# A change to a kernel

A Trainium2 kernel in raw Bass. Each change is traced through the code before it is run; then its result is given, and at the end why.

## The inputs

From the reference program:

~~~python
D_MODEL = 2048
BATCH = 1
SEQ = 256
DEPTH = 1
MLA_HEADS = 8
QK_NOPE = 128
QK_ROPE = 64
V_HEAD = 128
Q_LORA = 512
KV_LORA = 512
ROPE_THETA = 10000.0
SWA_Q_HEADS = 16
SWA_KV_HEADS = 2
SWA_GROUP = SWA_Q_HEADS // SWA_KV_HEADS
SWA_HEAD_DIM = 64
WINDOW = 128
BLOCK = 128
REL_BUCKETS = 32
REL_MAX_DIST = 128
MLP_HIDDEN = 4 * D_MODEL
EPS = 1e-6
MLA_WIDTH = MLA_HEADS * V_HEAD
SWA_WIDTH = SWA_Q_HEADS * SWA_HEAD_DIM
MIX_WIDTH = MLA_WIDTH + SWA_WIDTH
SWA_KV_WIDTH = SWA_KV_HEADS * SWA_HEAD_DIM
IN_WIDTH = Q_LORA + KV_LORA + QK_ROPE + SWA_WIDTH + 2 * SWA_KV_WIDTH
IN_SPLIT_POINTS = (
    Q_LORA,
    Q_LORA + KV_LORA,
    Q_LORA + KV_LORA + QK_ROPE,
    Q_LORA + KV_LORA + QK_ROPE + SWA_WIDTH,
    Q_LORA + KV_LORA + QK_ROPE + SWA_WIDTH + SWA_KV_WIDTH,
)
N_MEM = 256
D_MIX = D_MODEL
D_DELTA = D_MIX // 2
D_CONV = D_MIX - D_DELTA
DN_HEADS = 8
DN_HEAD_DIM = D_DELTA // DN_HEADS
DN_CONV_W = 4
DN_CHUNK = 64
CF_CONV_W = 31
XA_HEADS = 4
def setup_inputs(seed=0):
    out = dict(first_inputs(seed))
    for name, value in second_inputs(seed + 1).items():
        if name != "x":
            out[name + "_2"] = value
    return out
def setup_inputs(seed=0):
    import zlib
    import numpy as np
    out = dict(_drawn_inputs(seed))
    spreads = {}
    factors = {'q_a_norm': 6.762,
     'kv_a_norm': 4.733,
     'sinks': 5.742,
     'norm_mix_g_2': 3.559,
     'dn_norm_g_2': 8.0,
     'cf_dw_b_2': 3.141,
     'cf_ln_g_2': 19.651,
     'cf_ln_b_2': 19.602,
     'norm_xa_g_2': 8.0,
     'norm_mem_g_2': 8.0,
     'norm_mlp_g_2': 12.626,
     'norm_final_g_2': 8.004}
    for name, (base, spread) in spreads.items():
        noise = np.random.default_rng([zlib.crc32(name.encode()), seed]).standard_normal(out[name].shape)
        drawn = base * np.exp(spread * noise) if base else spread * noise
        out[name] = __import__('jax').numpy.asarray(drawn.astype(out[name].dtype))
    for name, factor in factors.items():
        out[name] = (out[name] * factor).astype(out[name].dtype)
    return out
~~~

## The kernel

This version passes the check below. Parts that the changes do not touch are left out, as marked.

~~~python
from contextlib import ExitStack
import numpy as np
import concourse.bass as bass
from concourse import mybir
P = 128
F32 = mybir.dt.float32
F32R = mybir.dt.float32r
BF16 = mybir.dt.bfloat16
I32 = mybir.dt.int32
ALU = mybir.AluOpType
ACT = mybir.ActivationFunctionType
AX = mybir.AxisListType.X
ADD, SUB, MUL, MAX, MIN = ALU.add, ALU.subtract, ALU.mult, ALU.max, ALU.min
# ... lines 14 to 16 left out
D = 2048
KT = D // P
# ... lines 19 to 23 left out
NW = 3
NR = 4
LEVELS = (1, 2, 4, 8, 16, 32, 64)
CONST_COLS = {}
def constants():
    i = np.arange(P)[:, None]
    j = np.arange(P)[None, :]
    bounds = [0] + list(range(1, 17)) + [int(np.ceil(16 * 2.0 ** (3 * t / 16))) for t in range(1, 16)] + [3e38]
# ... lines 32 to 54 left out
class Queue:
    def __init__(self, prog, name):
        self.prog, self.name, self.ops, self.seen = prog, name, [], {}
    def do(self, fn, waits=(), sig=None, inc=1):
        for w in flat(waits):
            name, value = w
            if self.seen.get(name, 0) < value:
                self.seen[name] = value
                self.ops.append((None, name, value))
        tok = None
        if sig is not None:
            assert self.prog.owner.setdefault(sig, self.name) == self.name
            self.prog.count[sig] = self.prog.count.get(sig, 0) + inc
            tok = (sig, self.prog.count[sig])
        self.ops.append((fn, sig, inc))
        return tok
def flat(ws):
# ... lines 72 to 76 left out
    for w in ws:
        yield from flat(w)
# ... lines 79 to 102 left out
class Stage:
    def __init__(self, p, name):
        self.p, self.name = p, name
    def act(self, out, in_, func, *w, **kw):
        return self.p.act.do(lambda e: e.activation(out, in_, func, **kw), w, self.name + "_a")
    def tt(self, out, a, b, op, *w):
        return self.p.dve.do(lambda e: e.tensor_tensor(out, a, b, op), w, self.name + "_v")
    def ptt(self, out, a, b, op, *w):
        return self.p.pool.do(lambda e: e.tensor_tensor(out, a, b, op), w, self.name + "_g")
    def ts(self, out, a, s1, op0, *w, s2=None, op1=None):
        if op1 is None:
            return self.p.dve.do(lambda e: e.tensor_scalar(out, a, s1, None, op0), w, self.name + "_v")
        return self.p.dve.do(lambda e: e.tensor_scalar(out, a, s1, s2, op0, op1), w, self.name + "_v")
    def stt(self, out, a, s, b, op0, op1, *w, accum_out=None):
        return self.p.dve.do(lambda e: e.scalar_tensor_tensor(out, a, s, b, op0, op1, accum_out=accum_out),
                             w, self.name + "_v")
    def red(self, out, a, op, *w):
        return self.p.dve.do(lambda e: e.tensor_reduce(out, a, AX, op), w, self.name + "_v")
    def copy(self, out, a, *w):
        return self.p.dve.do(lambda e: e.tensor_copy(out, a), w, self.name + "_v")
    def pred(self, out, mask, data, *w):
        return self.p.dve.do(lambda e: e.copy_predicated(out, mask, data), w, self.name + "_v")
    def recip(self, out, a, *w):
        return self.p.dve.do(lambda e: e.reciprocal(out, a), w, self.name + "_v")
    def vset(self, out, c, *w):
        return self.p.dve.do(lambda e: e.memset(out, c), w, self.name + "_v")
    def mm(self, out, l, r, *w, start=True, stop=True, sig=True):
        return self.p.pe.do(lambda e: e.matmul(out, l, r, start=start, stop=stop), w,
                            self.name + "_t" if sig else None)
    def tr(self, out, a, ident, *w, sig=True):
        return self.p.pe.do(lambda e: e.transpose(out, a, ident), w, self.name + "_t" if sig else None)
class Banks:
    def __init__(self, aps):
        self.aps, self.ready = aps, [(i, []) for i in range(len(aps))]
    def get(self):
        i, toks = self.ready.pop(0)
        return i, self.aps[i], toks
    def free(self, i, *toks):
        self.ready.append((i, list(toks)))
def rr(*gens):
    gens = list(gens)
    while gens:
        for g in list(gens):
            if next(g, "end") == "end":
                gens.remove(g)
        yield
# ... lines 149 to 157 stand in the diff
    at = [base]
    def place(name, shape, dt, offset=None):
        n = int(np.prod(shape[1:])) * (2 if dt == BF16 else 4)
# ... lines 161 to 165 left out
    Wt, _ = place("Wt", [P, NW, 2048], F32)
    WH, _ = place("WH", [P, NR, 1024], F32R)
    WL, _ = place("WL", [P, NR, 1024], F32R)
    XT, xt0 = place("XT", [P, 2, KT, 256], F32R)
    HT, ht0 = place("HT", [P, 2, KT, 256], F32R)
    H, h0 = place("H", [P, 2, D], F32)
    ncc = A["consts"].shape[1]
    CST, _ = place("CST", [P, ncc], F32)
    COL1, _ = place("COL1", [P, 128], F32)
    COL2, _ = place("COL2", [P, 3], F32)
    DNW, _ = place("DNW", [P, 96], F32)
    CFW, _ = place("CFW", [P, 248], F32)
    IDB, _ = place("IDB", [P, P], BF16)
    RBB, _ = place("RBB", [P, 3, 64], BF16)
    SINK, _ = place("SINK", [P, 16], F32)
    ALOG, _ = place("ALOG", [P, 16], F32)
    CS, _ = place("CS", [P, 2, 2, 32], F32)
    SM, _ = place("SM", [P, 576], F32)
    JK, _ = place("JK", [P, 512], F32)
# ... lines 185 to 191 left out
    def arena(name, shape, off, dt=F32):
        return place(name, shape, dt, ar0 + off)[0]
# ... lines 194 to 205 left out
    def dma(q, o, i, *w, sig):
        return q.do(lambda e: e.dma_start(o, i), w, sig, 16)
    plan, order = [], []
    def add_gemm(key, W, kts, chunks, segs=None):
# ... lines 210 to 213 left out
        for ci, ka, kb in segs:
# ... lines 215 to 217 left out
            c0, w = chunks[ci]
            for k0 in range(kts[0] + ka, kts[0] + kb, 4):
                plan.append((W, k0, c0, w))
# ... lines 221 to 225 left out
    bg = []
    def pump():
        for g in list(bg):
            if next(g, "end") == "end":
                bg.remove(g)
    def finish_bg():
        while bg:
            pump()
    def load(i):
        if i >= len(plan):
            return
        W, k0, c0, w = plan[i]
        src = W[k0 * P:(k0 + 4) * P, c0:c0 + w].rearrange("(t p) n -> p t n", p=P)
        dst = Wt[:, i % NW, 0:4 * w].rearrange("p (t n) -> p t n", t=4)
        if i < NW:
            for h in range(2):
                load_tok[(i, h)] = dma(p.sync, dst[:, 2 * h:2 * h + 2, :], src[:, 2 * h:2 * h + 2, :],
                                       sig=f"wfirst{i}{h}")
            return
        t = dma(p.sync, dst, src, split_tok[2 * (i - NW) + 1], sig=f"wload{i % NW}")
        load_tok[(i, 0)] = load_tok[(i, 1)] = t
    def split_to(n):
        while state["split"] <= min(n, 2 * len(plan) - 1):
# ... lines 249 to 254 left out
            a = st_w.act(hi, src, ACT.Copy, load_tok[(slot, h)], free)
# ... lines 256 to 260 left out
    def gemm(key, X, xtok, evac):
# ... lines 262 to 265 left out
        for ci, ka, kb, first, last_seg in segs:
            c0, w = chunks[ci]
# ... lines 268 to 272 left out
            for k2 in range(ka, kb, 2):
# ... lines 274 to 276 left out
                for kt in (k2, k2 + 1):
                    while xtok[kt] is None:
                        assert bg
# ... lines 280 to 294 left out
            if last_seg:
                gfree[gs] = evac(ci, c0, w, [G[gs][tb][:, 0:w] for tb in range(2)], tok)
# ... lines 297 to 305 left out
    add_gemm("w_out", A["w_out"], (0, KT), cols(0, D),
             [(0, 8, 16), (1, 8, 16), (0, 0, 8), (1, 0, 8), (2, 0, 16), (3, 0, 16)])
    def plan_mlp(tag, up, down):
        add_gemm(tag + "u0", up, (0, KT), up_chunks[0])
        for e in range(8):
            if e < 7:
                add_gemm(f"{tag}u{e + 1}", up, (0, KT), up_chunks[e + 1])
            add_gemm(f"{tag}d{e}", down, (8 * e, 8 * e + 8), cols(0, D))
# ... lines 314 to 316 left out
    add_gemm("xk", A["xa_wk_2"], (0, KT), cols(0, D))
# ... lines 318 to 394 left out
    def gen_prep():
        yield from gen_loads()
# ... lines 397 to 422 left out
    def newton(st, r, x, t, scale, *w):
        a = st.ts(x, x, scale, MUL, w, s2=EPS, op1=ADD)
        b = st.stt(t, r, -0.5, r, MUL, MUL, w)
        b = st.tt(t, t, x, MUL, a, b)
        return st.stt(r, t, 1.5, r, ADD, MUL, b)
    jk = [None]
    def rsqrt_of(st, rs, ss, lv, scale, *w):
        a = st.act(lv, ss, ACT.Ln, w, t_c, scale=scale, bias=cst("eps"))
        a = st.act(rs, lv, ACT.Exp, a, scale=-0.5)
        return newton(st, rs, ss, lv, scale, a)
    def square_sum(st, src, dst, *w):
        jk[0] = st.act(JK[:, 0:src.shape[-1]], src, ACT.Square, w, jk[0], accum_out=dst)
        return jk[0]
    class Norm:
        def __init__(self, name, src, kts, gain, dst, done, row_gain=None, squared=False):
            self.st, self.src, self.kts, self.gain, self.dst, self.done = Stage(p, name), src, kts, gain, dst, done
            self.n, self.row_gain, self.squared = kts // 4, row_gain, squared
            self.sums = [small(2 * self.n).rearrange("p (b c) -> p b c", b=2) for _ in range(1 + (row_gain is not None))]
            self.ss, self.lv, self.rs, self.r1 = (small(2) for _ in range(4))
            self.sq, self.seen, self.tok = [], 0, None
        def chunk(self, c, toks, dfree=None):
            st, src = self.st, [self.src(tb, c) for tb in range(2)]
            while not gains(self.gain):
                yield
            t_gain = gains(self.gain)
            if self.row_gain is not None:
                row, t_row = self.row_gain
                for tb in range(2):
                    a = square_sum(st, src[tb], self.sums[1][:, tb, c:c + 1], toks[tb])
                    self.sq.append(a)
                    toks[tb] = st.tt(src[tb], src[tb], row[:, c * 512:(c + 1) * 512], MUL, toks[tb], a, t_row)
            for pr in range(2):
                bi, bk, bf = banks.get()
                for q in range(2):
                    for tb in range(2):
                        o = (2 * pr + q) * P
                        t = st.tr(bk[:, q * 256 + tb * P:q * 256 + (tb + 1) * P], src[tb][:, o:o + P], ident, toks[tb],
                                  bf, t_c, sig=(q == 1 and tb == 1))
                k0 = 4 * c + 2 * pr
                for kt in (k0, k0 + 1):
                    h = st.act(self.dst(0, kt), bk[:, (kt - k0) * 256:(kt - k0 + 1) * 256], ACT.Copy, t, dfree, t_gain,
                               scale=g1(self.gain, kt))
                for kt in (k0, k0 + 1):
                    self.done[kt] = st.stt(self.dst(1, kt), bk[:, (kt - k0) * 256:(kt - k0 + 1) * 256],
                                           g1(self.gain, kt), self.dst(0, kt).bitcast(F32), MUL, SUB, h, dfree, t_gain)
                banks.free(bi, self.done[k0 + 1], h)
                if pr == 0:
                    yield
            for tb in range(2):
                self.sq.append(square_sum(st, src[tb], self.sums[0][:, tb, c:c + 1], toks[tb]))
            self.seen += 1
            if self.seen == self.n:
                yield
                self.tok = self.scale()
            yield
        def scale(self):
            st, scale = self.st, 1.0 / (self.kts * P)
            if self.row_gain is not None:
                a = st.red(self.ss, self.sums[1], ADD, self.sq)
                b = rsqrt_of(st, self.r1, self.ss, self.lv, scale, a)
                a = st.red(self.ss, self.sums[0], ADD, b)
                for _ in range(2):
                    a = st.tt(self.ss, self.ss, self.r1, MUL, a)
                a = rsqrt_of(st, self.rs, self.ss, self.lv, scale, a)
                return st.tt(self.rs, self.rs, self.r1, MUL, a)
            a = st.red(self.ss, self.sums[0], ADD, self.sq)
            a = rsqrt_of(st, self.rs, self.ss, self.lv, scale, a)
            if self.squared:
                a = st.tt(self.r1, self.rs, self.rs, MUL, a)
            return a
        def ready(self):
            while self.tok is None:
                assert bg
                pump()
            return self.tok
    def h_chunk(tb, c):
        return H[:, tb, c * 512:(c + 1) * 512]
# ... lines 500 to 503 left out
    def split2(st, hi, lo, src, *w):
        a = st.act(hi, src, ACT.Copy, *w)
# ... lines 506 to 508 left out
    turn_in = chain(*(n_in.chunk(c, [t_x[c], t_x[c]]) for c in range(4)))
# ... lines 510 to 512 left out
    bg.append(turn_in)
# ... lines 514 to 527 left out
    def gen_angles():
        st = Stage(p, "rope0")
        ang, n, nh, nl, r, c = (RT[:, i // 2, (i % 2) * 128:(i % 2) * 128 + 64].rearrange("p (b k) -> p b k", b=2)
                                for i in range(6))
        for tb in range(2):
            a = st.ts(ang[:, tb, :], cst("inv"), PF[:, tb:tb + 1], MUL, t_pf, t_c, t_c2)
        a = st.ts(n, ang, float(1.0 / TWO_PI), MUL, a, s2=MAGIC, op1=ADD)
        a = st.ts(n, n, MAGIC, SUB, a)
        a = st.ts(nh, n, 1.0 / 4096.0, MUL, a, s2=MAGIC, op1=ADD)
        a = st.ts(nh, nh, MAGIC, SUB, a, s2=4096.0, op1=MUL)
        a = st.tt(nl, n, nh, SUB, a)
        yield
        src = ang
        for cc in (C1, C2, C3):
            for part in (nh, nl):
                a = st.stt(r, part, -cc, src, MUL, ADD, a)
                src = r
        a = st.ts(r, r, 3.1415925, MIN, a, s2=-3.1415925, op1=MAX)
        b = st.ts(c, r, float(np.pi / 2), ADD, a)
        d = st.ts(ang, c, float(np.pi), ALU.is_gt, b, s2=-float(TWO_PI), op1=MUL)
        d = st.tt(c, c, ang, ADD, d)
        d = st.ts(c, c, 3.1415925, MIN, d, s2=-3.1415925, op1=MAX)
        st.act(CS[:, 1, :, :], r, ACT.Sin, a)
        t_cs[0] = st.act(CS[:, 0, :, :], c, ACT.Sin, d)
        p.act.do(lambda e: e.preload_act_table_set("natural_log_exp_and_others"))
# ... lines 553 to 559 stand in the diff
        c = st.ts(TMP[:, 0, :], PF[:, 130:258], -1.0, MUL, s2=PF[:, 1:2], op1=ADD)
        b = st.pred(ND[:, 1, :], cst("ge").bitcast(I32), TMP[:, 0, :], b, c, t_c2)
        a = st.ts(ND[:, :, :], ND[:, :, :], 0.0, MAX, a, b)
        yield
# ... lines 564 to 566 left out
        def above(k, *w):
            blk, hf = todo[k]
            nd = ND[:, blk, hf * 64:hf * 64 + 64].unsqueeze(2).to_broadcast([P, 64, 33])
            thr = cst("bounds").unsqueeze(1).to_broadcast([P, 64, 33])
            return st.tt(CC[:, :, :], nd, thr, ALU.is_ge, a, w)
        def onehot(c, free):
            return st.tt(OH[:, :, :], CC[:, :, 0:32], CC[:, :, 1:33], SUB, c, free)
        c = above(0)
# ... lines 575 to 580 stand in the diff
                bi, bk, bf = banks.get()
                bb = bk.bitcast(BF16)
                for g in range(8):
                    k0 = (g2 * 8 + g) * 4
                    t = st.tr(bb[:, g * P:(g + 1) * P], OH[:, k0:k0 + 4, :].rearrange("p k j -> p (k j)"),
                              IDB[:, :], o, bf, t_idb, sig=(g == 7))
                e = st.act(OHT[:, g2, :], bb, ACT.Copy, t, oht_free)
# ... lines 588 to 593 left out
            for g2 in range(2):
# ... lines 595 to 604 left out
                if blk == 0:
                    e = st.tt(dst, src, cst("negq")[:, k0:k0 + 32].unsqueeze(2).to_broadcast([P, 32, 16]), ADD, t)
                else:
                    e = st.act(dst, src, ACT.Copy, t)
# ... lines 609 to 615 left out
    def ev_win(ci, c0, w, acc, tok):
        st = Stage(p, "evwin")
        res = []
        ci = (ci + 2) % 5
        for tb in range(2):
            dst = PC[:, tb, c0:c0 + w] if ci < 2 else PS[:, tb, c0 - 1024:c0 - 1024 + w]
            pre = n_in.ready()
            e = (st.act(dst, acc[tb], ACT.Copy, tok, pre, scale=n_in.rs[:, 0:1]) if tb == 0
                 else st.ts(dst, acc[tb], n_in.rs[:, 1:2], MUL, tok, pre))
# ... lines 625 to 631 stand in the diff
                lambda part, kt, o=4 * ci: CT[:, part, o + kt, :], tok_c[ci])
           for ci, nm in enumerate(("q_a_norm", "kv_a_norm"))]
    Q = inht("Q", [P, 2, 1536], 0)
# ... lines 635 to 645 left out
    def rope(x1, x2, nh, *w):
        c, sn = (CS[:, i, :, :].unsqueeze(2).to_broadcast([P, 2, nh, 32]) for i in range(2))
# ... lines 648 to 651 left out
        return st2.tt(x2, t[2], t[3], ADD, a)
    def gen_swa():
        st = st3
        while (4, 1) not in tok_p or n_in.tok is None:
            yield
        hfree = [tok_x, n_in.sq]
        kr = PS[:, :, 0:64].unsqueeze(2)
# ... lines 659 to 661 left out
        for tb in range(2):
# ... lines 663 to 667 left out
        for tb in range(2):
            for g in range(2):
                src = PS[:, tb, 1088 + 64 * g:1152 + 64 * g].unsqueeze(1).to_broadcast([P, 2, 64])
# ... lines 671 to 676 left out
        t_k = st.act(KTD[:, :, :].rearrange("p g t -> p (g t)"), bk, ACT.Copy, t, hfree)
# ... lines 678 to 680 left out
        for pr in range(4):
# ... lines 682 to 687 left out
            t_q[pr] = st.act(QST[:, 2 * pr:2 * pr + 2, :].rearrange("p a t -> p (a t)"), bk, ACT.Copy, t, hfree)
# ... lines 689 to 691 left out
        for _ in rr(swa_heads(0, t_q, t_k), swa_heads(1, t_q, t_k)):
            yield
        t_swa[0] = [tok_y[13], tok_y[15]]
    def swa_heads(par, t_q, t_k):
        st = Stage(p, f"swa{par}")
        mx, ms, es, sm_, rd = (small(8) for _ in range(5))
        s_free = pt_free = t_free = None
        PTS = PTS2[par]
        spare = [t_cols, t_rbb, t_pf, t_col0, t_bias[0], [n_in.sq, tok_x]]
        if par:
            for _ in range(4):
# ... lines 703 to 705 left out
        for hg in (par, par + 2):
            g = hg // 2
            ready = []
            for i in range(4):
# ... lines 710 to 716 left out
                a = st.stt(sb[:, 0, i, :], bk[:, 0:128], 0.125, BIAS[:, h, 0, :], MUL, ADD, t, spare, s_free)
                b = st.stt(sb[:, 1, i, :], bk[:, 128:256], 0.125, BIAS[:, h, 1, :], MUL, ADD)
                c = st.stt(TMP[:, par, :], bk[:, 256:384], 0.125, BIAS[:, h, 1, :], MUL, ADD, t_free)
# ... lines 720 to 724 left out
            sk = SINK[:, 4 * hg:4 * hg + 4].unsqueeze(1).to_broadcast([P, 2, 4])
# ... lines 726 to 729 left out
            b = st.ts(mx, mx, -1.0, MUL, a)
# ... lines 731 to 734 left out
                e1.append(st.act(v[:, i, :], v[:, i, :], ACT.Exp, b, bias=mx[:, i:i + 1], accum_out=sm_[:, i:i + 1]))
                if i % 4 == 3:
                    yield
# ... lines 738 to 743 stand in the diff
                bi, bk, bf = banks.get()
                for i in range(4):
                    t = st.tr(bk[:, i * P:(i + 1) * P], sb[:, tb, i, :], ident, n, bf, sig=(i == 3))
                for i in range(2):
                    bv = bk[:, 256 * i:256 * i + 256].rearrange("p (h q) -> p h q", h=2)
                    if tb == 0:
                        ev.append(st.act(PTS[i][:, :, 0, :], bv, ACT.Copy, t, pt_free, spare))
                    else:
                        for j, mk in ((1, "gt"), (2, "le")):
                            ev.append(st.tt(PTS[i][:, :, j, :], bv, cst(mk).unsqueeze(1).to_broadcast([P, 2, P]), MUL, t,
# ... lines 754 to 782 left out
    def ev_tok(key):
        st = Stage(p, "ev" + key)
        c, isq = int(key[-1]), key[0] == "q"
        dst, norm = (Q, n_c[0]) if isq else (KV, n_c[1])
        def evac(ci, c0, w, acc, tok):
            res = []
# ... lines 789 to 791 left out
            for tb in range(2):
                d = dst[:, tb, c0:c0 + w]
                res.append(st.act(d, acc[tb], ACT.Copy, w_, scale=norm.rs[:, 0:1]) if tb == 0
                           else st.ts(d, acc[tb], norm.rs[:, 1:2], MUL, w_))
            (tok_q if isq else tok_kv)[c] = res
            if isq:
                bg.insert(0, gen_rope(c))
            return res
# ... lines 800 to 807 left out
    def gen_mla(h):
        st = Stage(p, f"mla{h % 6}")
        u = h % 6
        B = HB[u]
        mx, nm, sm_, rd = (small(2) for _ in range(4))
# ... lines 813 to 816 left out
        last = [t_swa[0], n_c[0].tok, n_c[1].tok, tok_c, hb_free[u]]
        tq, tkv = [tok_q[(192 * h) // 512], tok_q[hq]], tok_kv[h // 2]
        bi, bk, bf = banks.get()
        for tb in range(2):
            st.tr(bk[:, tb * P:(tb + 1) * P], Q[:, tb, 192 * h:192 * h + 128], ident, bf, tq, sig=False)
        for tb in range(2):
            t = st.tr(bk[0:64, 256 + tb * P:256 + (tb + 1) * P], Q[:, tb, 192 * h + 128:192 * h + 192], ident,
                      t_rope[hq], sig=(tb == 1))
        e1 = st.act(B["QN"][:, :], bk[:, 0:256], ACT.Copy, t, last)
        e3 = st.act(B["QR"][0:64, :], bk[0:64, 256:512], ACT.Copy, t, last)
        banks.free(bi, e3)
        bi, bk, bf = banks.get()
        for tb in range(2):
# ... lines 830 to 839 left out
        a = st.stt(pp[:, 0:128], bk[:, 0:128], SC, cst("negq"), MUL, ADD, t, last)
        b = st.stt(pp[:, 128:384], bk[:, 128:384], SC, CST[:, a0:a0 + 256], MUL, ADD)
# ... lines 842 to 844 left out
        c = st.ts(nm, mx, -1.0, MUL, a, b)
# ... lines 846 to 850 left out
        a = st.ts(pp[:, 0:128], pp[:, 0:128], rd[:, 0:1], MUL, c)
        b = st.ts(pp[:, 128:384], pp[:, 128:384], rd[:, 1:2], MUL, c)
# ... lines 853 to 856 left out
        e = st.act(B["PT"][:, :], bk[:, 0:384], ACT.Copy, t, last)
# ... lines 858 to 867 left out
    bg.append(chain(gen_prep(), gen_bias(), gen_swa()))
    t_win[0] = gemm("w_in", xt, tok_x, ev_win)
    for key in QKV:
        if key == "q2":
            bg.extend(gen_mla(i) for i in range(8))
# ... lines 873 to 876 left out
    t_hx = dma(p.sync, H[:, :, :], x_v, t_swa[0], sig="ld_x")
    def ev_h(name, norm=None, scaled=None):
        st = Stage(p, name)
        def evac(ci, c0, w, acc, tok):
            res = []
            for tb in range(2):
                d = H[:, tb, c0:c0 + w]
                if scaled is None:
                    res.append(st.tt(d, d, acc[tb], ADD, tok, t_hx))
                else:
                    res.append(st.stt(d, d, scaled.r1[:, tb:tb + 1], acc[tb], MUL, ADD, tok, scaled.tok))
            if norm is not None:
                bg.append(norm.chunk(ci, list(res)))
            return res
# ... lines 891 to 896 left out
    def mlp(tag, norm, X, HB_, ev_last):
# ... lines 898 to 902 left out
        st = Stage(p, f"hid{tag}")
# ... lines 904 to 906 left out
        def turn(u, e, ci, toks, free):
            b = e % 2
            for pr in range(2):
                bi, bk, bf = banks.get()
                for i in range(2):
                    for tb in range(2):
                        c = (2 * pr + i) * P
                        t = st.tr(bk[:, i * 256 + tb * P:i * 256 + (tb + 1) * P], U2[:, u, tb, c:c + P], ident, toks,
# ... lines 915 to 922 left out
        def ev_up(e):
            free = hid_free[e % 2]
            tok_hid[e % 2][:] = [None] * 8
            def evac(ci, c0, w, acc, tok):
                u = n[0] % 3
                n[0] += 1
                toks, res = [], []
                for tb in range(2):
                    r = st.act(U[:, u, tb, :], acc[tb], ACT.Relu, tok, u_free[u], norm.ready(),
                               scale=norm.r1[:, tb:tb + 1])
                    s = st.stt(U2[:, u, tb, :], acc[tb], 0.0, U[:, u, tb, :], MAX, MUL, r, u_free[u])
                    toks.append(s)
                    res.append(s)
                bg.append(turn(u, e, ci, toks, free))
                return res
# ... lines 938 to 946 left out
    MEM = arena("MEM", [P, 2, D], 40960)
    FN = arena("FN", [P, D], 0)
    m_v = A["mem_2"].rearrange("a (b p) n -> p (a b) n", p=P)
    t_fn = dma(p.sync, FN[:, :], A["final_norm"].partition_broadcast(P), t_wo, sig="ld_fn")
    t_mem = dma(p.sync, MEM[:, :, :], m_v, t_wo, sig="ld_mem")
# ... lines 952 to 956 left out
    bg.append(chain(*(n_mem.chunk(c, [t_mem, t_mem], t_hid) for c in range(4))))
# ... lines 958 to 960 left out
    AC = arena("AC", [P, 8, 256], 21504)
# ... lines 962 to 974 left out
    LNA = arena("LNA", [P, 8, 256], 8256)
    LNR = arena("LNR", [P, 256], 58368)
    KVS = arena("KVS", [P, 2, 512], 29696)
# ... lines 978 to 981 left out
    tok_k, tok_qn, tok_v = [None, None], [None, None], [None, None]
    t_zz, t_ba = [], []
    qa_free, qe_free = [None, None], [None, None]
# ... lines 985 to 991 stand in the diff
        yield
        o = GA[:, :, c * 512:(c + 1) * 512]
        g = stm.tt(o, o, QE2[:, :, :], MUL, a, t_ga[(c, 0)], t_ga[(c, 1)])
        free["ge"] = free["qe2"] = g
        yield
        for pr in range(2):
# ... lines 998 to 1004 left out
            a = stm.act(CP[:, ct:ct + 2, 30:286], bk.rearrange("p (c t) -> p c t", c=2), ACT.Copy, t, t_pad)
# ... lines 1006 to 1009 left out
    def conv31():
        cb = g_at("cf_dw_b_2")
        for c in range(8):
            t_conv[c] = stc.ts(AC[:, c, :], CP[:, c, 0:256], CFW[:, c:c + 1], MUL, t_cp, memx, t_cols,
                               s2=COL1[:, cb + c:cb + c + 1], op1=ADD)
        yield
        left, u_free, k = None, [None, None], 0
        def add(u, g, a):
            cs = slice(4 * g, 4 * g + 4)
            u_free[u] = stc.tt(AC[:, cs, :], AC[:, cs, :], PRD[u][:, :, :], ADD, a, t_conv[cs])
            t_conv[cs] = [u_free[u]] * 4
        for j in range(1, 31):
            for g in range(2):
                u = k % 2
                k += 1
                a = [stc.act(PRD[u][:, i, :], CP[:, 4 * g + i, j:j + 256], ACT.Copy, t_cp, u_free[u], t_cols,
                             scale=CFW[:, 8 * j + 4 * g + i:8 * j + 4 * g + i + 1]) for i in range(4)]
# ... lines 1027 to 1030 left out
                for _ in range(pace[0]):
                    yield
        add(*left)
        yield
    def g_at(name):
        return gcol[name]
    def qkv(kind, c, e, n):
# ... lines 1038 to 1043 stand in the diff
                for tb in range(2):
                    o = (2 * pr + i) * P
                    t = st.tr(bk[:, i * 256 + tb * P:i * 256 + (tb + 1) * P], QB[:, tb, o:o + P], ident, bf, e,
                              sig=(i == 1 and tb == 1))
            a = st.act(QC[:, 2 * pr:2 * pr + 2, 3:259], bk.rearrange("p (c t) -> p c t", c=2), ACT.Copy, t,
# ... lines 1049 to 1053 left out
        for j in range(4):
            for i in range(4):
                w = DNW[:, j * 24 + "qkv".index(kind) * 8 + 4 * c + i:][:, 0:1]
                if j == 0:
                    tk[i] = st.act(A_[:, i, :], QC[:, i, 0:256], ACT.Copy, a, qa_free[u], free["ge"], t_cols, scale=w)
                else:
                    tk[i] = st.stt(A_[:, i, :], QC[:, i, j:j + 256], w, A_[:, i, :], MUL, ADD, tk[i])
            yield
        free["qc"] = tk[3]
        qa, qe = (t[:, :, :].rearrange("p c t -> p (c t)") for t in (A_, E_))
        a = yield from sigm_steps(st, qe, qa, tk, qe_free[v], free["qe2"], memx)
        yield
# ... lines 1066 to 1071 stand in the diff
                    t = st.tr(bk[:, i * P:(i + 1) * P], A_[:, i, tb * P:(tb + 1) * P], ident, bf, a, sig=(i == 3))
                w = st.act(VT[:, tb, 4 * c:4 * c + 4, :].rearrange("p h d -> p (h d)"), bk, ACT.Copy, t, memx, qe_free)
                banks.free(bi, w)
            tok_v[c] = w
# ... lines 1076 to 1088 left out
        d = st.act(qe, qe, ACT.Exp, d, scale=-0.5)
        yield
        dst = (KTn if kind == "k" else QTn)[:, 4 * c:4 * c + 4, :].rearrange("p c t -> p (c t)")
        r = st.stt(dst, qa, 1.0 if kind == "k" else float(128.0 ** -0.5), qe, MUL, MUL, d, memx)
# ... lines 1093 to 1099 left out
    def ev_mix(ci, c0, w, acc, tok):
        res = []
# ... lines 1102 to 1104 left out
        def put(tb, o, x, *w):
            return (stm.act(o, x, ACT.Copy, w, scale=n_mix.rs[:, 0:1]) if tb == 0
                    else stm.ts(o, x, n_mix.rs[:, 1:2], MUL, w))
        for tb in range(2):
# ... lines 1109 to 1115 left out
            else:
                z0 = c0 - 3072
# ... lines 1118 to 1123 left out
            res.append(r)
        t_mx[ci] = res
        if ci == 2:
            bg.append(gate(2, 0))
# ... lines 1128 to 1134 stand in the diff
            bg.append(qkv(*qkv_at[ci], res, ci - 4))
        return res
    def memx_all():
        n_mem.ready()
        return memx, n_mem.tok
    def start_conv():
        t = stm.vset(QC[:, :, 0:3], 0.0, free["qc"])
        t_pad2[0] = t
        bg.append(chain(conv31(), gen_ln()))
        yield
    kx, vx = (nc.dram_tensor(n, [2 * P, D], F32).ap().rearrange("(b p) n -> p b n", p=P) for n in ("kx", "vx"))
    def gates():
        st = Stage(p, "gates")
        v = [small(16).rearrange("p (b h) -> p b h", b=2) for _ in range(5)]
        be, x, nx, gv, gl = v
        a = st.ts(be, BA[:, :, 0:8], LOW, MAX, t_ba)
        dt = ALOG[:, 8:16].unsqueeze(1).to_broadcast([P, 2, 8])
        b = st.tt(x, BA[:, :, 8:16], dt, ADD, t_late)
        b = st.ts(nx, x, -1.0, MUL, b)
        b = st.tt(nx, nx, x, MAX, b)
        yield
        a = st.act(be, be, ACT.Exp, a, scale=-1.0)
        b = st.act(nx, nx, ACT.Exp, b, scale=-1.0)
# ... lines 1158 to 1160 left out
        a = st.ts(be, be, 1.0, ADD, a)
        t_be = st.recip(be, be, a)
        a = st.stt(x, x, 0.0, nx, MAX, ADD, b)
        t_g = st.stt(gv, x, -1.0, gl[:, 0:1, :].to_broadcast([P, 2, 8]), MUL, MUL, a, c)
# ... lines 1165 to 1168 left out
        gc, eg, nbeg = (small(16).rearrange("p (b h) -> p b h", b=2) for _ in range(3))
# ... lines 1170 to 1174 left out
        n = st.stt(nbeg, be, -1.0, eg, MUL, MUL, e, t_be)
        GT.update(be=be, gv=gv, gc=gc, eg=eg, nbeg=nbeg)
        t_gt.extend([a, e, n])
        yield
    def gen_ln():
        st = Stage(p, "cln")
        fl = lambda t: t[:, :, :].rearrange("p c t -> p (c t)")
        bi, bk, bf = banks.get()
        for c in range(8):
            t = st.mm(bk[:, 0:256], cst("mean"), AC[:, c, :], t_conv[c], bf, start=(c == 0), stop=(c == 7))
        a = st.tt(AC[:, :, :], AC[:, :, :], bk[:, 0:256].unsqueeze(1).to_broadcast([P, 8, 256]), SUB, t)
        banks.free(bi, a)
        yield
        b = st.act(fl(LNA), fl(AC), ACT.Square, a)
        yield
        bi, bk, bf = banks.get()
        for c in range(8):
            t = st.mm(bk[:, 0:256], cst("mean"), LNA[:, c, :], b, bf, start=(c == 0), stop=(c == 7))
        a = st.ts(LNA[:, 0, :], bk[:, 0:256], 1.0, MUL, t, s2=EPS, op1=ADD)
        banks.free(bi, a)
        yield
        b = st.act(LNR[:, :], LNA[:, 0, :], ACT.Ln, a)
        b = st.act(LNR[:, :], LNR[:, :], ACT.Exp, b, scale=-0.5)
# ... lines 1198 to 1211 stand in the diff
            ev.append(e)
        yield
# ... lines 1214 to 1219 stand in the diff
        for c in range(2):
            hl.append(st.act(HT[:, 0, 8 + 4 * c:12 + 4 * c, :], LNA[:, 4 * c:4 * c + 4, :], ACT.Copy, ev[c], t_xs))
        yield
        for c in range(2):
            a = st.tt(HT[:, 1, 8 + 4 * c:12 + 4 * c, :], LNA[:, 4 * c:4 * c + 4, :],
# ... lines 1225 to 1229 left out
    def gen_delta():
        st = Stage(p, "delta")
        be, gv, gc, eg, nbeg = (GT[n] for n in ("be", "gv", "gc", "eg", "nbeg"))
# ... lines 1233 to 1235 left out
        prev = [t_mixg, t_gt, tok_k, tok_qn, tok_v, qa_free, qe_free]
        def h3(bk):
            return bk.rearrange("p (h c) -> p h c", h=4)
        def bc(v, n=8):
            return v.unsqueeze(2).to_broadcast([P, n, P])
        def mk(name, n=8):
            return cst(name).unsqueeze(1).to_broadcast([P, n, P])
        def decay(b, *w):
            return st.tt(M[:, :, :], bc(gv[:, b, :]), mk("le"), MUL, w)
        a = decay(0, prev)
        for b in range(2):
# ... lines 1247 to 1249 left out
            for hb in range(2):
                bi, bk, bf = banks.get()
                t = st.mm(bk, cst("ones"), M[:, 4 * hb:4 * hb + 4, :].rearrange("p h c -> p (h c)"), a, bf)
                ev.append(st.tt(DT[:, 4 * hb:4 * hb + 4, :], h3(bk), bc(gc[:, b, 4 * hb:4 * hb + 4], 4), SUB, t, prev))
# ... lines 1254 to 1256 left out
            c = st.tt(DT[:, :, :], DT[:, :, :], mk("negt"), ADD, ev)
# ... lines 1258 to 1261 left out
            for hb in range(2):
                bi, bk, bf = banks.get()
                t = st.mm(bk, cst("ones"), M[:, 4 * hb:4 * hb + 4, :].rearrange("p h c -> p (h c)"), a, bf)
                ev.append(st.tt(AT[:, 4 * hb:4 * hb + 4, :], h3(bk), DT[:, 4 * hb:4 * hb + 4, :], MUL, t, t_dt, prev))
# ... lines 1266 to 1271 stand in the diff
                for i in range(4):
                    k = KTn[:, 4 * hb + i, lo:hi]
                    t = st.mm(bk[:, i * P:(i + 1) * P], k, k, tok_k, bf, sig=(i == 3))
# ... lines 1275 to 1285 left out
                t_kb.append(st.act(KB[b][:, hs, :].rearrange("p h c -> p (h c)"), bk, ACT.Copy, t, prev))
# ... lines 1287 to 1292 left out
            p_free = [prev, o_red[0]]
            bts = [BT, DT]
            t_bt = st.tt(BT[:, :, :], AT[:, :, :], mk("lev1"), MUL, t_at, prev)
            if b == 0:
                t_kd = st.tt(KB[0][:, :, :], KB[0][:, :, :], DT[:, :, P - 1:P].to_broadcast([P, 8, P]), MUL, t_kb, t_dt)
            bt_free = [prev, [t_qk, t_dt] + ([t_kd] if b == 0 else [])]
            yield
            for li, lev in enumerate(LEVELS):
                bt = bts[li % 2]
                t_p = []
                for hb in range(2):
                    hs = slice(4 * hb, 4 * hb + 4)
# ... lines 1305 to 1312 left out
                    t_p.append(st.act(PP[:, hs, :].rearrange("p h c -> p (h c)"), bk, ACT.Copy, t, p_free))
                    banks.free(bi, t_p[-1])
                bt_free[li % 2] = t
                if lev == 1:
                    t_mt = [st.tt(MT[:, hs, :], mk("ident", 4), bt[:, hs, :], SUB, t_bt, prev)
                            for hs in (slice(0, 4), slice(4, 8))]
# ... lines 1319 to 1323 left out
                if lev == 1:
                    for hb in range(2):
                        hs = slice(4 * hb, 4 * hb + 4)
# ... lines 1327 to 1331 left out
                for hb in range(2):
                    hs = slice(4 * hb, 4 * hb + 4)
# ... lines 1334 to 1353 left out
            if b == 1:
                for hb in range(2):
# ... lines 1356 to 1360 left out
                    for i in range(4):
                        h = 4 * hb + i
                        r = st.stt(VT[:, b, h, :], bk[:, i * P:(i + 1) * P], nbeg[:, b, h:h + 1], VT[:, b, h, :],
                                   MUL, ADD, t, t_vb)
# ... lines 1365 to 1367 left out
            for hb in range(2):
                hs = slice(4 * hb, 4 * hb + 4)
# ... lines 1370 to 1374 left out
                t_u[hb] = st.act(U[:, hs, :].rearrange("p h c -> p (h c)"), bk, ACT.Copy, t, u_free)
# ... lines 1376 to 1380 left out
            for hb in range(2):
                hs = slice(4 * hb, 4 * hb + 4)
# ... lines 1383 to 1386 left out
                t_o_[hb] = st.act(VT[:, b, hs, :].rearrange("p h c -> p (h c)"), bk, ACT.Copy, t)
# ... lines 1388 to 1395 left out
                if b == 0:
                    s1_tok[hb] = st.act(QTn[:, hs, 0:P], h3(bk), ACT.Copy, t)
# ... lines 1398 to 1401 left out
            if b == 1:
                yield
                for hb, bi, bk, ts in t_s:
                    for i in range(4):
                        h = 4 * hb + i
                        r = st.stt(VT[:, b, h, :], bk[:, i * P:(i + 1) * P], eg[:, b, h:h + 1], VT[:, b, h, :],
                                   MUL, ADD, ts, t_o_[hb])
                    t_o_[hb] = r
                    banks.free(bi, r)
            prev = [t, t_o_]
            bg.append(gen_o(b, list(t_o_), p_free))
    o_red, t_xs = [None, None], [None, None]
    def gen_o(b, toks, p_free):
        st = Stage(p, f"out{b}")
        ss, lv, rs = small(8), small(8), small(8)
        sq = E0
        yield
        a = st.act(sq[:, :, :], VT[:, b, :, :], ACT.Square, toks, p_free)
        yield
        o_red[b] = a = st.red(ss, sq[:, :, :], ADD, a)
        yield
        a = st.act(lv, ss, ACT.Ln, a, scale=1.0 / P, bias=cst("eps"))
# ... lines 1424 to 1430 stand in the diff
            hs = slice(4 * i, 4 * i + 4)
            v = VT[:, b, hs, :].rearrange("p h c -> p (h c)")
            a = st.tt(v, v, Z[i][:, b, :], MUL, a, t_zs[(i, b)])
# ... lines 1434 to 1437 left out
        st = Stage(p, "turn_o")
        for pr in range(4):
# ... lines 1440 to 1445 left out
            h = st.act(hi_, bk, ACT.Copy, t, t_xs, scale=COL2[:, 2:3])
            a = st.stt(lo_, bk, COL2[:, 2:3], hi_.bitcast(F32), MUL, SUB, h, t_xs)
# ... lines 1448 to 1452 left out
    def sigm_steps(st, o, x, *w):
        t = st.act(o, x, ACT.Abs, *w)
        t = st.act(o, o, ACT.Exp, t, scale=-1.0)
        t = st.act(o, o, ACT.Ln, t, bias=cst("ones")[:, 0:1])
        yield
        t = st.stt(o, x, 0.0, o, MIN, SUB, t)
        yield
# ... lines 1460 to 1471 stand in the diff
        pump()
    st_kv = Stage(p, "evkvx")
    t_st = [None]
    def ev_spill(dst, name, toks):
        def evac(ci, c0, w, acc, tok):
            res = [st_kv.act(KVS[:, 0, :], acc[0], ACT.Copy, tok, t_st[0], free["qe"], scale=n_mem.rs[:, 0:1]),
                   st_kv.ts(KVS[:, 1, :], acc[1], n_mem.rs[:, 1:2], MUL, tok, t_st[0], free["qe"])]
            t_st[0] = dma(p.sync, dst[:, :, c0:c0 + w], KVS[:, :, :], res, sig=name)
            toks[ci] = t_st[0]
            return res
        return evac
    bg.insert(0, gen_delta())
    bg.append(gen_z())
# ... lines 1485 to 1487 left out
    XV = arena("XV", [P, 2, D], 0)
    XKT = arena("XKT", [P, KT, 256], 16384)
    XKB = arena("XKB", [P, 2, D], 32768)
# ... lines 1491 to 1493 left out
    def gen_xk():
        while None in tok_m:
            yield
        t_lk.append(dma(p.sync, XKB[:, :, :], kx, list(t_kx.values()), tok_m, sig="ld_kx"))
        t_lv.append(dma(p.sync, XV[:, :, :], vx, list(t_vx.values()), tok_m, sig="ld_vx"))
        for _ in range(8):
            yield
        for pr in range(8):
# ... lines 1502 to 1508 left out
            t_xk[pr] = (stx.act(o, bk, ACT.Copy, t, tok_m) if pr % 2 else stx.copy(o, bk, t, tok_m))
# ... lines 1510 to 1513 left out
    bg.append(gen_xk())
    n_xa = next_norm("lnxa", "norm_xa_g_2", xt)
    t_wo2 = gemm("w_out_2", ht, tok_m, ev_h("evwo2", n_xa, n_mix))
    QX = arena("QX", [P, 2, 2, 512], 32768)
# ... lines 1518 to 1524 left out
    def head(h, e):
        st = stx
# ... lines 1527 to 1529 left out
        for pr in range(2):
# ... lines 1531 to 1536 left out
            tq.append(st.act(QXT[:, u, 2 * pr:2 * pr + 2, :].rearrange("p c t -> p (c t)"), bk, ACT.Copy, t, x_free[u],
# ... lines 1538 to 1542 left out
        for tb in range(2):
# ... lines 1544 to 1548 left out
        a = st.ts(mx, mx, -XSC, MUL, a)
        yield
        r = [st.act(v[:, tb, :], bk[:, tb * 256:(tb + 1) * 256], ACT.Exp, a, x_free[u], t_xk, scale=XSC,
# ... lines 1552 to 1555 left out
        a = [st.ts(v[:, tb, :], v[:, tb, :], rd[:, tb:tb + 1], MUL, a) for tb in range(2)]
# ... lines 1557 to 1562 left out
        e = st.act(PXT[:, u, :, :].rearrange("p m t -> p (m t)"), bk, ACT.Copy, t, x_free[u], t_xk)
# ... lines 1564 to 1578 left out
    def ev_xq(ci, c0, w, acc, tok):
# ... lines 1580 to 1582 left out
        res = [stx.act(QX[:, u, 0, :], acc[0], ACT.Copy, tok, qx_free[u], scale=n_xa.rs[:, 0:1]),
               stx.ts(QX[:, u, 1, :], acc[1], n_xa.rs[:, 1:2], MUL, tok, qx_free[u])]
        bg.append(head(ci, res))
        return res
    gemm("xq", xt, n_xa.done, ev_xq)
    n_m2 = next_norm("lnm2", "norm_mlp_g_2", xt, squared=True)
# ... lines 1589 to 1594 stand in the diff
        def __init__(self):
            self.sums, self.sq = small(8).rearrange("p (b c) -> p b c", b=2), []
            self.toks = [[None] * 4, [None] * 4]
        def __call__(self, ci, c0, w, acc, tok):
            res = []
# ... lines 1600 to 1611 stand in the diff
    finish_bg()
# ... lines 1613 to 1625 stand in the diff
        p.run(ctx)
NAMES = ["x", "positions", "rel_bias", "attn_norm", "w_in", "q_a_norm", "w_q_b", "kv_a_norm", "w_kv_b", "sinks",
         "w_out", "mlp_norm", "w_up", "w_down", "final_norm", "mem_2", "norm_mix_g_2", "w_in_2", "dn_conv_w_2",
         "dn_a_log_2", "dn_dt_bias_2", "dn_norm_g_2", "cf_dw_w_2", "cf_dw_b_2", "cf_ln_g_2", "cf_ln_b_2", "w_out_2",
         "norm_xa_g_2", "norm_mem_g_2", "xa_wq_2", "xa_wk_2", "xa_wv_2", "xa_wo_2", "norm_mlp_g_2", "mlp_w1_2",
         "mlp_w2_2", "norm_final_g_2"]
LAYERED = {"x", "rel_bias", "final_norm", "mem_2", "norm_final_g_2"}
def kernel(**inputs):
    import concourse.bacc as bacc
    from concourse.bass_utils import run_bass_kernel_spmd
# ... lines 1636 to 1645 left out
    out = nc.dram_tensor("out_0", (1, 256, D), F32, kind="ExternalOutput").ap()
# ... lines 1647 to 1649 left out
~~~

## The check

Each version is built for the chip and then run in the instruction-level simulator with its race detector on. The run must end, and the outputs must be finite and agree with the reference within bounds. A version can fail by a data race, a semaphore race, a deadlock, NaN or inf, wrong values, a read of memory that it has not written, or a refusal by the build. The simulator fills memory that was never written with NaN and refuses most reads of bytes that still belong to an earlier tile.

## Change 1, to the kernel above

~~~diff
--- before.py
+++ after.py
@@ -149,9 +149,8 @@
 def chain(*gens):
     for g in gens:
         yield from g
-def drain(g):
-    for _ in g:
-        pass
+def one_step():
+    yield
 def build(nc, A, out):
     p = Prog(nc)
     base = -(-nc.sbuf_base // 64) * 64
@@ -553,7 +552,6 @@
         yield
     t_cs = [None]
     def gen_bias():
-        yield from gen_angles()
         st = stb
         a = st.ts(ND[:, 0, :], PF[:, 2:130], -1.0, MUL, t_pf, s2=PF[:, 0:1], op1=ADD)
         b = st.ts(ND[:, 1, :], PF[:, 2:130], -1.0, MUL, s2=PF[:, 1:2], op1=ADD)
@@ -575,6 +573,7 @@
         yield
         o = onehot(c, None)
         yield
+        yield from gen_angles()
         for k, (blk, hf) in enumerate(todo):
             ev = []
             for g2 in range(2):
@@ -625,7 +624,7 @@
             res.append(e)
             tok_p[(ci, tb)] = e
         if ci in (0, 1):
-            bg.insert(0, n_c[ci].chunk(0, list(res)))
+            bg.insert(0, chain(one_step(), n_c[ci].chunk(0, list(res))))
         return res
     tok_c = [[None] * 4, [None] * 4]
     n_c = [Norm(f"ln_c{ci}", lambda tb, c, o=512 * ci: PC[:, tb, o:o + 512], 4, nm,
@@ -738,6 +737,7 @@
             d = st.tt(sm_, sm_, es, ADD, e1, e2)
             d = st.recip(rd, sm_, d)
             n = st.tt(v, v, rd.unsqueeze(2).to_broadcast([P, 8, P]), MUL, d)
+            yield
             yield
             ev = []
             for tb in range(2):
@@ -985,7 +985,7 @@
     tok_z = [[t_zz, qa_free], [t_zz, qa_free]]
     t_ga, t_cp = {}, [None] * 8
     free = {"ge": None, "qe2": None, "qb": None, "qc": None, "qa": qa_free, "qe": qe_free}
-    pace = [3]
+    pace = [2]
     def gate(ci, c):
         e = t_mx[ci]
         a = yield from sigm_steps(stm, QE2[:, :, :], GE[:, :, :], e, free["qe2"])
@@ -1038,6 +1038,7 @@
         st = stq
         u, v = (0, 1, 0, 1, 0, 1)[n], (0, 1, 0, 1, 0, 0)[n]
         A_, E_ = QA[u], QE[v]
+        yield
         for pr in range(2):
             bi, bk, bf = banks.get()
             for i in range(2):
@@ -1066,6 +1067,7 @@
         a = st.tt(qa, qa, qe, MUL, a)
         yield
         if kind == "v":
+            yield
             for tb in range(2):
                 bi, bk, bf = banks.get()
                 for i in range(4):
@@ -1128,7 +1130,7 @@
         if ci == 3:
             bg.append(chain(gate(3, 1), start_conv()))
         if ci == 9:
-            pace[0] = 0
+            pace[0] = 1
         if ci == 10:
             bg.append(gates())
         if ci in qkv_at:
@@ -1198,14 +1200,18 @@
         yield
         a = st.stt(LNA[:, 1, :], LNR[:, :], -0.5, LNR[:, :], MUL, MUL, b)
         a = st.tt(LNA[:, 1, :], LNA[:, 1, :], LNA[:, 0, :], MUL, a)
-        a = st.stt(LNR[:, :], LNA[:, 1, :], 1.5, LNR[:, :], ADD, MUL, a)
-        a = st.tt(LNA[:, :, :], AC[:, :, :], LNR[:, :].unsqueeze(1).to_broadcast([P, 8, 256]), MUL, a, t)
-        yield
-        b = []
+        r = st.stt(LNR[:, :], LNA[:, 1, :], 1.5, LNR[:, :], ADD, MUL, a)
+        yield
+        m, b = [], []
+        for g4 in range(2):
+            cs = slice(4 * g4, 4 * g4 + 4)
+            m.append(st.tt(LNA[:, cs, :], AC[:, cs, :], LNR[:, :].unsqueeze(1).to_broadcast([P, 4, 256]), MUL, r, t))
+            yield
         for c in range(8):
             g, bb = (COL1[:, gcol[n] + c:gcol[n] + c + 1] for n in ("cf_ln_g_2", "cf_ln_b_2"))
-            b.append(st.ts(AC[:, c, :], LNA[:, c, :], g, MUL, a, s2=bb, op1=ADD))
-        yield
+            b.append(st.ts(AC[:, c, :], LNA[:, c, :], g, MUL, m, s2=bb, op1=ADD))
+            if c % 4 == 3:
+                yield
         ev = []
         for c in range(2):
             e = yield from sigm_steps(st, LNA[:, 4 * c:4 * c + 4, :], AC[:, 4 * c:4 * c + 4, :], b)
@@ -1214,6 +1220,7 @@
         for c in range(2):
             cs = slice(4 * c, 4 * c + 4)
             ev[c] = st.tt(LNA[:, cs, :], AC[:, cs, :], LNA[:, cs, :], MUL, ev[c])
+            yield
         while t_xs[1] is None:
             yield
         hl = []
@@ -1266,6 +1273,7 @@
                 banks.free(bi, ev[-1])
             yield
             t_at, t_qk, t_kb = [], [], []
+            pace[0] = 0
             for hb in range(2):
                 hs = slice(4 * hb, 4 * hb + 4)
                 bi, bk, bf = banks.get()
@@ -1424,7 +1432,9 @@
         r = st.act(rs, lv, ACT.Exp, a, scale=-0.5)
         yield
         a = newton(st, rs, ss, lv, 1.0 / P, r)
+        yield
         a = st.tt(VT[:, b, :, :], VT[:, b, :, :], rs.unsqueeze(2).to_broadcast([P, 8, P]), MUL, a)
+        yield
         for i in range(2):
             while t_zs[(i, b)] is None:
                 yield
@@ -1460,12 +1470,14 @@
         return st.act(o, o, ACT.Exp, t)
     def gen_z():
         st = Stage(p, "silu_z")
-        prev = None
+        for _ in range(8):
+            yield
         for b in range(2):
             for i in range(2):
                 a = yield from sigm_steps(st, ZT[:, i, :], Z[i][:, b, :], tok_z[i], t_zs[(i, 0)] if b else None)
                 yield
                 t_zs[(i, b)] = st.tt(Z[i][:, b, :], Z[i][:, b, :], ZT[:, i, :], MUL, a)
+                yield
     o_tok = [None, None]
     t_mixg = gemm("mix", ht, mix_x, ev_mix)
     while not t_gt or None in tok_v:
@@ -1589,6 +1601,7 @@
     t_xo = gemm("xo", ht, tok_yx, ev_h("evxo", n_m2))
     FG = arena("FG", [P, D], 0)
     t_fg = dma(p.sync, FG[:, :], A["norm_final_g_2"].partition_broadcast(P), t_xo, sig="ld_fg")
+    FO = arena("FO", [P, 2, D], 40960)
     o_v = out.rearrange("a (b p) n -> p (a b) n", p=P)
     st_l = Stage(p, "last")
     class Last:
@@ -1600,12 +1613,11 @@
             for tb in range(2):
                 d = H[:, tb, c0:c0 + w]
                 r = st_l.tt(d, d, acc[tb], ADD, tok)
-                a = square_sum(st_l, d, self.sums[:, tb, ci:ci + 1], r)
-                self.sq.append(a)
+                self.sq.append(square_sum(st_l, d, self.sums[:, tb, ci:ci + 1], r))
                 res.append(r)
             for tb in range(2):
-                d = H[:, tb, c0:c0 + w]
-                self.toks[tb][ci] = st_l.tt(d, d, FG[:, c0:c0 + w], MUL, self.sq, t_fg)
+                self.toks[tb][ci] = st_l.tt(FO[:, tb, c0:c0 + w], H[:, tb, c0:c0 + w], FG[:, c0:c0 + w], MUL, res,
+                                            t_xo, t_fg)
             return res
     fin = Last()
     mlp("m2", n_m2, xt, HT, fin)
@@ -1613,13 +1625,18 @@
     ss, lv, rs = small(2), small(2), small(2)
     a = st_l.red(ss, fin.sums, ADD, fin.sq)
     a = rsqrt_of(st_l, rs, ss, lv, 1.0 / D, a)
+    t_out = []
     for c in range(4):
         for tb in range(2):
-            d = H[:, tb, c * 512:(c + 1) * 512]
+            d = FO[:, tb, c * 512:(c + 1) * 512]
             t = fin.toks[tb][c]
-            e = (st_l.act(d, d, ACT.Copy, a, t, scale=rs[:, 0:1]) if tb == 0 and c < 2
+            on_act = tb == 0 and c < 2
+            e = (st_l.act(d, d, ACT.Copy, a, t, scale=rs[:, 0:1]) if on_act
                  else st_l.ts(d, d, rs[:, tb:tb + 1], MUL, a, t))
-            t_out = dma(p.sync, o_v[:, tb, c * 512:(c + 1) * 512], d, e, sig="st_out")
+            if tb == 0 and c >= 2:
+                t_out.append(dma(p.act, o_v[:, tb, c * 512:(c + 1) * 512], d, e, sig="st_outa"))
+            else:
+                t_out.append(dma(p.sync, o_v[:, tb, c * 512:(c + 1) * 512], d, e, sig="st_out"))
     p.sync.do(lambda e: e.nop(), [t_out])
     assert state["half"] == 2 * len(plan)
     with ExitStack() as ctx:
~~~

### Trace

1. Hunks in order.
   - `drain` is removed and `one_step` added.
   - `gen_angles()` moves from the head of `gen_bias` to after the first `onehot`. It writes RT, CS and `t_cs`.
   - `n_c[ci].chunk` starts one pump later.
   - `swa_heads` yields once more before its transposes.
   - `pace` goes 3 to 2, then 0 to 1, and becomes 0 inside `gen_delta`.
   - `qkv` gains a yield at its start, and another for kind "v".
   - `gen_ln` splits the LNA product into two halves and adds yields.
   - `gen_o` and `gen_z` gain yields.
   - A new arena `FO` [P,2,2048] F32 sits at offset 40960. `Last` writes FO instead of H.
   - The output DMAs are split over `p.sync` (`st_out`) and `p.act` (`st_outa`), and `t_out` becomes a list.

2. `drain`: no printed line calls it. Lines left out could, but nothing printed shows a use. `one_step` is a generator that yields None, and `next(g, "end")` compares None with "end", so it is not dropped early. `chain` then reaches the chunk.

3. `gen_angles` moved. Who reads CS before it is written? `rope` reads CS, and `gen_swa` follows `gen_bias` in `chain(gen_prep(), gen_bias(), gen_swa())`, so angles still come first there. `gen_rope` is started by `ev_tok` after the whole `w_in` gemm; its lines are left out. The chain reaches angles only a few pumps later than before. Inside `gen_angles`, each step carries `a`, and `Sin` waits for `a` or `d`. RT's placement relative to CC, OH and ND is left out, so an overlap cannot be decided. The local names `n`, `c`, `a` are its own, so `o` and `c` in `gen_bias` survive.

4. The delayed `n_c` chunk: can its consumer meet None? `gemm` has `while xtok[kt] is None: assert bg`, and `ready()` pumps while `self.tok is None`. The entry stays in `bg` until it ends, so both loops make progress.

5. The `swa_heads` yield: `n` is a local token passed to every transpose. `sb` of this parity is not rewritten before the generator resumes. The other parity uses `PTS2[1]` and `TMP[:, 1, :]`. `banks.get` comes after the yield, so no bank is held over it. `t_swa[0]` is set slightly later. Whether `gen_mla` loops until it is set stands in lines 813 to 816, left out.

6. `qkv`: QB is read by the transposes one pump later. Could the next `ev_mix` overwrite it first? A chunk has `range(ka, kb, 2)`, eight trips for 16 K tiles, and the transposes take roughly two or three steps. The pump placement is left out, but each chunk's generator is shifted by the same amount. For v slots 0,1,0,1,0,0, the entries n=4 and n=5 share QE[0]; the second starts about one chunk later and reaches `sigm_steps` some seven steps after that. No printed line shows an inversion. The "v" yield falls after `a = st.tt(qa, qa, qe...)`, and that token is carried to the transposes.

7. `pace`: `for _ in range(pace[0])` accepts 2, 1 and 0. `gen_delta` only reads the closure list. With 1 instead of 0, the convolution advances more slowly but keeps yielding, and the `while t_xs[1] is None` loop is on another generator. Nothing waits in a cycle.

8. `gen_ln`: r writes LNR after reading LNA[:,1]. For g4=0, LNA[:,0:4] is written with waits r and t. LNA[:,0] was read by `Ln` on ScalarE; r follows that through b and the DVE chain. For g4=1, LNA[:,4:8] was read by PE, and t covers it. Then AC[:,c] is written with waits on both entries of `m`, so both reads of AC are complete. At c=3 and c=7 it yields. `sigm_steps` receives the complete list b, eight tokens. The values match the single product.

9. `gen_o` and `gen_z`: `a` persists across yields. VT is multiplied in place, then `t_zs[(i, b)]` is awaited by `while ... is None`. The eight initial yields only delay `t_zs`. The removed `prev = None` is not read in the printed body.

10. `FO`: 2*2048*4 = 16384 bytes, offsets 40960 to 57344, the range MEM had. XKB (32768 to 49152) overlaps it. MEM and FN (0 to 8192) were loaded around the first `mlp`; that helper's own arenas are left out. FG again takes 0 to 8192. Do older readers of the range finish? The FO write waits `t_xo`, the result of the `xo` gemm, which consumes `tok_yx` from all heads. XKB's transposes feed those heads. The first write is after them.

11. `Last`: r writes H. Square reads H, and the FO product reads H with wait `res`; two reads need no order. The final scale waits `a` and `fin.toks[tb][c]`, then the DMA waits e. VectorE takes three SBUF operands starting at partition 0, which is legal. FG is awaited by `t_fg`. Values equal the former H*g*rs.

12. The output DMAs. `Queue.do` asserts one owner per sig: `st_out` belongs to sync and `st_outa` to act, so the assert holds. With inc 16, the tokens in loop order are st_out 16, 32 (c=0); 48, 64 (c=1); st_outa 16, st_out 80 (c=2); st_outa 32, st_out 96 (c=3). All eight go into `t_out`.

13. What does `nop` wait for? `do` runs `for w in flat(waits)` and emits `self.ops.append((None, name, value))` whenever `seen` is lower. With rising values every token passes: st_out >= 16, >= 32, >= 48, >= 64, st_outa >= 16, st_out >= 80, st_outa >= 32, st_out >= 96. Before the change, the single last token gave only st_out >= 128, which needs every increment.

14. Is st_out >= 16 tied to the first DMA? All six sync DMAs are issued before the nop, each waiting only for its scaling op e, never for the previous DMA. The Trainium skill's DMA page says completion is not FIFO per issuing engine, and that two in-flight DMAs on one semaphore let a wait for 16 be filled by the other's engine increments. So >= 16 can be met by a mix of the first and second DMA, and likewise 32 to 80. The act semaphore has the same form at 16. Compare `wfirst{i}{h}`, where each in-flight load has its own semaphore, and `ev_spill`, where each DMA waits `t_st[0]` through `res`. The data would still be complete once 96 and 32 are reached, so the values are right; the ambiguity is in the intermediate waits. `flat`'s first lines and `Prog.run` are left out; the printed loop shows no merging.

15. Weighing. Buffer accesses in the reordered generators are closed by carried tokens as far as printed. The one concrete departure is the set of partial waits on `st_out` and `st_outa` with several DMAs in flight, which is what a semaphore race check names. The doubt is whether the detector treats same-queue DMA increments as ordered. The forecast is a semaphore race at the tail, with a pass as the close alternative.

Verdict before the run: it fails with a semaphore race (chance of passing: 45 in 100).

### Result

The version failed with a semaphore race.

~~~text
SemaphoreRace: SP (I-1133) waits for semaphore $252 st_out >= 16, which can be met by SP (I-1117) (incremented it to 16) and also by SP (I-1127) (incremented it to 96): on hardware the wait may pass after either.
~~~

## Trying a fix

Step 14 found it, on step 13's count: SP's nop (I-1133) waits for st_out >= 16, which I-1117 or the last sync store, I-1127 (to 96), can meet. The repair must wait only on full totals, 96 and 32, for both semaphores; they are the last two tokens.

~~~diff
--- before.py
+++ after.py
@@ -1638,5 +1638,5 @@
             else:
                 t_out.append(dma(p.sync, o_v[:, tb, c * 512:(c + 1) * 512], d, e, sig="st_out"))
-    p.sync.do(lambda e: e.nop(), [t_out])
+    p.sync.do(lambda e: e.nop(), t_out[-2:])
     assert state["half"] == 2 * len(plan)
     with ExitStack() as ctx:
~~~

At c=3, the act store's token is st_outa 32 and the sync store's is st_out 96. Each wait counts every increment of its semaphore, two and six stores of 16, so no uncounted increment can meet it. All eight stores stay covered and both queues stay in use. The remaining risk is a fault in the moved generators or in FO's range that this message hid; the carried tokens make that less likely. Chance of passing: 88 in 100.

The patched version passed the check.

The run confirms that waiting for the two totals passes, not run on a chip. The patch removes the partial waits that the message reports and takes back no part of the change. It only quiets the check: both versions of the nop end by requiring st_out >= 96 and st_outa >= 32, so by the code it waits for the same eight stores either way. The statement above that the repair "must wait only on full totals" is too strict: a semaphore for each store, or stores that each wait for the one before, would also meet the rule. The slice `t_out[-2:]` is right only while the last two appended tokens belong to different semaphores, as at c=3. The printed code shows no second place to mend: in `ev_spill` each store waits for the one before. No run tested the moved generators alone.

## Why change 1 failed

The rule is that a wait for at least a count of DMA increments is safe against a DMA increment that it did not count only where that increment is ordered after the wait, or after the increments that the wait counted. The Trainium skill's DMA page gives the ground: completion is not FIFO per issuing engine. Before the change `t_out` kept only the last token, 128 for eight DMAs, so no increment was left uncounted.

On a chip a partial wait may pass early, but nothing reads between it and the final waits in the same list, which still require all increments. By the code, only the checker objects; not run on a chip.

The trace in hindsight. The forecast was right. Steps 12, 13 and 14 decided it, and they hold. Step 7 is false where it says that `gen_delta` "only reads the closure list": the added line `pace[0] = 0` stores into it, as step 1 says. The store only changes how often `conv31` yields, and the patched version keeps it. The doubt in step 15, "whether the detector treats same-queue DMA increments as ordered", is settled: it does not. Steps 2, 3, 4, 5, 6 and 10 leaned on left-out lines, among them the RT placement, the pump placement and the arenas of `mlp`. The patched version keeps those changes and met no fault under the same check. The act-side wait at 16 that step 14 also suspected is absent from the patched version too; the message does not name it.

To carry over. When a change collects completion tokens of several DMAs that share one semaphore into a list of waits, check whether intermediate counts become waits while later DMAs are in flight. Wait for each semaphore's final total, give each DMA its own semaphore, or order each later DMA after the wait or after the increments that the wait counts.
